# A change to a kernel

A Trainium2 kernel in raw Bass. Each change is traced through the code before it is run; then its result is given, and at the end why.

## The inputs

From the reference program:

~~~python
D_MODEL = 1024
BATCH = 1
SEQ = 256
DEPTH = 1
SB_HEADS = 8
SB_HEAD_DIM = 64
MLA_HEADS = 8
QK_NOPE_DIM = 64
QK_ROPE_DIM = 32
V_HEAD_DIM = 64
Q_LORA_RANK = 256
KV_LORA_RANK = 128
SB_WIDTH = SB_HEADS * SB_HEAD_DIM
MLA_WIDTH = MLA_HEADS * V_HEAD_DIM
D_MIX = SB_WIDTH + MLA_WIDTH
IN_COLS = 3 * SB_WIDTH + Q_LORA_RANK + KV_LORA_RANK + QK_ROPE_DIM
D_FF = 2816
CONV_WIDTH = 3
PLE_DIM = 256
Q_BLOCK = 128
ROPE_THETA = 10000.0
NORM_EPS = 1e-6
MAX_POS_OFFSET = 4096
CHUNK = 64
D_MIX_2 = D_MODEL
C_CONV = D_MIX_2 // 4
CONV_WIDTH_2 = 31
N_HEADS = 8
HEAD_DIM = 64
D_ATT = N_HEADS * HEAD_DIM
D_Q_LAT = 256
D_KV_LAT = 128
IDX_HEADS = 8
IDX_DIM = 64
TOPK_MAX = 256
C_POOL = D_MIX_2 // 4
POOL_WINDOWS = (2, 4, 8, 16)
POOL_GROUP = C_POOL // 4
N_GROUPS = 4
EXPERTS_PER_GROUP = 8
N_EXPERTS = N_GROUPS * EXPERTS_PER_GROUP
D_EXPERT = 512
MOE_BLOCK = 128
EPS = 1e-6
IN_SPLITS = (C_CONV, C_CONV, D_Q_LAT, D_KV_LAT, IDX_HEADS * IDX_DIM, IDX_DIM, IDX_HEADS, C_POOL)
def setup_inputs(seed=0):
    out = dict(first_inputs(seed))
    for name, value in second_inputs(seed + 1).items():
        if name != "x":
            out[name + "_2"] = value
    return out
def setup_inputs(seed=0):
    import zlib
    import numpy as np
    out = dict(_drawn_inputs(seed))
    spreads = {}
    factors = {'conv_b': 6.183,
     'g_ple_gate': 5.526,
     'b_ple_gate': 8.0,
     'norm1_g_2': 8.0,
     'conv_b_2': 52.749,
     'conv_ln_g_2': 8.0,
     'conv_ln_b_2': 50.986,
     'q_norm_g_2': 8.0,
     'kv_norm_g_2': 8.0,
     'w_uq_2': 3.159,
     'w_uk_2': 3.061,
     'pool_scale_2': 5.623,
     'norm2_g_2': 5.33,
     'router_g_b_2': 8.0,
     'router_e_b_2': 8.0}
    for name, (base, spread) in spreads.items():
        noise = np.random.default_rng([zlib.crc32(name.encode()), seed]).standard_normal(out[name].shape)
        drawn = base * np.exp(spread * noise) if base else spread * noise
        out[name] = __import__('jax').numpy.asarray(drawn.astype(out[name].dtype))
    for name, factor in factors.items():
        out[name] = (out[name] * factor).astype(out[name].dtype)
    return out
~~~

## The kernel

This version passes the check below. Parts that the changes do not touch are left out, as marked.

~~~python
import math
import concourse.bass as bass
from concourse import mybir
from contextlib import ExitStack
import numpy as np
F32 = mybir.dt.float32
F32R = mybir.dt.float32r
I32 = mybir.dt.int32
ALU = mybir.AluOpType
ACT = mybir.ActivationFunctionType
AX = mybir.AxisListType
S = 256
NE = 32
RING = 7
SLOT = 4096
EPS = 1e-6
BIG = 1e30
GONE = -3.4e38
OUTSIDE = -3.0e38
# ... lines 20 to 26 left out
NCOLS = 0
# ... lines 28 to 37 left out
class Queue:
    def __init__(self, sem, serial=False):
        self.sem, self.count, self.items, self.serial = sem, 0, [], serial
    def __call__(self, fn, *waits, inc=1):
        if self.serial and self.count:
            waits += ((self.sem, self.count),)
        waits = tuple(list(w) if isinstance(w, list) else w for w in waits)
        self.items.append((waits, fn, self.sem if inc else None, 1))
        self.count += 1 if inc else 0
        return (self.sem, self.count)
    def dma(self, fn, sem, value, *waits):
        self.items.append((waits, fn, sem, 16))
        return (sem, value)
    def emit(self, eng):
        seen = {}
        def wait(w):
# ... lines 54 to 59 left out
            sem, v = w
            if v > seen.get(id(sem), 0):
                eng.wait_ge(sem, v)
                seen[id(sem)] = v
        for waits, fn, sem, by in self.items:
            for w in waits:
                wait(w)
            ins = fn(eng)
            if sem is not None:
                ins.then_inc(sem, by)
def build(nc, A, out):
    with ExitStack() as ctx:
        def sb(name, shape, dt=F32):
            return ctx.enter_context(nc.sbuf_tensor(name, shape, dt))
        def sem(name):
            return ctx.enter_context(nc.semaphore(name))
        ring = sb("ring", [128, RING * SLOT])
        xT = sb("xT", [128, 2048])
        with nc.sbuf_tensor("fr_h", [128, 2048], F32R) as fr_h:
            pass
        hT = sb("hT", [128, 2048])
        sq = sb("sq", [128, 2048])
        yT = sb("yT", [128, 2048])
        with nc.sbuf_tensor("fr", [128, 17408], F32R) as fr:
            pass
        ar = sb("ar", [128, 17408])
# ... lines 86 to 88 left out
        rb = sb("rb", [128, 2, S])
        sd = sb("sd", [128, 2, S])
        misc = sb("misc", [128, 304])
        ps = ctx.enter_context(nc.psum_tensor("ps", [128, 8, 512], F32))
        pe, act, dve = (Queue(sem(f"s_{n}")) for n in ("pe", "act", "dve"))
        pool = Queue(sem("s_pool"), serial=True)
        sp = Queue(None)
        s_ring = [sem(f"s_ring{i}") for i in range(RING)]
        s_out = sem("s_out")
        def load(name, dst, src, *waits):
            return sp.dma(lambda e: e.dma_start(dst, src), sem(f"s_{name}"), 16, *waits)
        def col(name, k=0, n=1):
            o = COL[name][0] + k
            return cols[:, o:o + n]
# ... lines 103 to 105 left out
        def tile(buf, k, o=0):
            return buf[:, o + k * S:o + (k + 1) * S]
        def bank(b, lo=0, hi=512):
            return ps[:, b, lo:hi]
# ... lines 110 to 112 left out
        class Slot:
            def __init__(self, src, n, extra=None):
                if extra is not None:
                    name, places, waits = extra
                    self.i, self.parts, s_, lo = None, [], sem(f"s_{name}"), 0
                    for c, dst in enumerate(places):
                        hi = lo + dst.shape[1]
                        self.ready = sp.dma(lambda e, dst=dst, lo=lo, hi=hi: e.dma_start(dst, src[:, lo:hi]), s_, 16 * c + 16,
                                            waits)
                        self.parts.append((lo, hi, dst))
                        lo = hi
                    return
                i = turn[0] % RING
                turn[0] += 1
                self.i = i
                uses[i] += 1
                dst = self.mem = ring[:, i * SLOT:i * SLOT + n]
                self.ready = sp.dma(lambda e: e.dma_start(dst, src), s_ring[i], 16 * uses[i], freed[i])
            def ap(self, lo, n):
                if self.i is None:
                    for a, b, m in self.parts:
                        if a <= lo and lo + n <= b:
                            return m[:, lo - a:lo - a + n]
                return self.mem[:, lo:lo + n]
            def free(self, token):
                if self.i is not None:
                    freed[self.i] = token
        def stream(name, j, n=SLOT, extra=None):
            return Slot(A[name][j][:, 0:n], n, extra)
        read = [None] * 8
        nextb = [0]
        def take():
            b = nextb[0] % 8
            nextb[0] += 1
            return b
        def mm(o, l, r, start, stop, *waits, inc=0):
            return pe(lambda e: e.matmul(o, l, r, start=start, stop=stop, skip_group_check=True), *waits, inc=inc)
        def chain(o, pairs, *waits, first=True):
            n = len(pairs)
            for k, p in enumerate(pairs):
                t = mm(o, p[0], p[1], first and k == 0, k == n - 1, list(waits) if k == 0 else None,
                       p[2] if len(p) > 2 else None, inc=int(k == n - 1))
            return t
        def a_copy(o, i, *w, scale=1.0):
            return act(lambda e: e.activation(o, i, ACT.Copy, scale=scale), *w)
        def a_fn(o, i, f, *w, **kw):
            return act(lambda e: e.activation(o, i, f, **kw), *w)
        def v_copy(o, i, *w):
            return dve(lambda e: e.tensor_copy(o, i), *w)
        def v_tt(o, a, b, op, *w):
            return dve(lambda e: e.tensor_tensor(o, a, b, op), *w)
        def v_ts(o, a, s1, s2, op0, op1, *w):
            if op1 is None:
                return dve(lambda e: e.tensor_scalar(o, a, s1, None, op0), *w)
            return dve(lambda e: e.tensor_scalar(o, a, s1, s2, op0, op1), *w)
        def v_stt(o, a, s, b, op0, op1, *w):
            return dve(lambda e: e.scalar_tensor_tensor(out=o, in0=a, scalar=s, in1=b, op0=op0, op1=op1), *w)
        def p_tt(o, a, b, op, *w):
            return pool(lambda e: e.tensor_tensor(o, a, b, op), *w)
# ... lines 172 to 179 left out
        d_cols = load("cols", cols[:, 8:NCOLS], A["cols"][:, 8:NCOLS])
        d_con = load("con", con[:, :], A["con"])
        pos_i = ar[:, 15360:15360 + S].bitcast(I32)
        d_pos = load("pos", pos_i, A["pos"])
        ident, ntri, ones = cn("ident"), cn("ntri"), cn("ones")
        eps = misc[:, 0:1]
        t_eps = dve(lambda e: e.memset(misc[:, 0:1], EPS))
        def norm_scale(src, nt, dim, which, *waits, at=0, b=None):
            t = a_fn(sq[:, at:at + nt * S], src, ACT.Square, *waits)
            b = take() if b is None else b
            t = chain(bank(b, 0, S), [(ones, tile(sq, k, at)) for k in range(nt)], t, read[b], d_con)
            r = rb[:, which, :]
            t = a_fn(sd[:, which, :], bank(b, 0, S), ACT.Sqrt, t, t_eps, bias=eps, scale=1.0 / dim)
            read[b] = t
            return r, dve(lambda e: e.reciprocal(r, sd[:, which, :]), t)
        def apply_norm(dst, src, gain, nt, r, t_r, *waits, at=0):
            out_t = []
# ... lines 197 to 233 stand in the diff
        qn, kvn, cosT, sinT, rt = 12800, 13312, 13568, 13824, 14080
        cond, modp, pA, rxo = 15104, 6144, 16384, 17152
        oT = hT
        def wide(ap, n):
            return ap.rearrange("p (o t) -> p o t", o=1).broadcast_to([128, n, ap.shape[1]])
        def by(ap, n):
# ... lines 240 to 242 left out
        def spread_cond(*waits):
            c = ar[:, cond:cond + 256]
            t = pool(lambda e: e.memset(c, 0.0), *waits)
            t_cond.append(pool(lambda e: e.tensor_copy(by(c, 32)[:, :, 0], silu_c), t, t_silu))
# ... lines 247 to 251 left out
        th = []
# ... lines 253 to 256 left out
        def tiles_of(w, m, nt=8, ncol=512, width=128, src=None, toks=None, at=0):
            src, toks = (hT, th) if src is None else (src, toks)
            return [(w.ap(k * ncol + m, width), tile(src, k, at), toks[k]) for k in range(nt)]
# ... lines 260 to 268 left out
        for name, add, dst in (("sin", 0.0, sinT), ("cos", 0.25, cosT)):
# ... lines 270 to 317 left out
        read[1] = t_rc = v_ts(rcol, ps[:, 1, 0:2], 1.0 / 128, None, ALU.mult, None, t)
        def pair(buf, i, n=768):
            return ar[:, buf + (i % 2) * 768:buf + (i % 2) * 768 + n]
        def strict(ap, *w):
            v = ap.rearrange("p (h n) -> p h n", n=384)
            ts = []
# ... lines 324 to 377 left out
        mod = misc[:, 256:304]
        t_mod, part_of = [], {}
        def mod_slot(j):
            w = stream("modw", j)
            b = 4
            for k in range(8):
                q = 32 * (k % 4)
                t = mm(ps[q:q + 32, b, :], ar[:, cond + 32 * k:cond + 32 * k + 32], w.ap(k * 512, 512), k < 4, k >= 4,
                       w.ready, t_cond[-1], read[b], inc=int(k == 7))
            w.free(t)
            p = ar[:, modp + 512 * (j % 2):modp + 512 * (j % 2) + 512]
            read[b] = t = v_copy(p, bank(b), t, part_of.get(j - 2))
            part_of[j] = t
            if j not in (0, 8):
                mod_sum(j - 1)
        def mod_sum(j):
            p, mb = ar[:, modp + 512 * (j % 2):modp + 512 * (j % 2) + 512], 5
            for i in range(4):
                t = mm(ps[:, mb, i:i + 1], p[:, 128 * i:128 * i + 128], ones[:, 0:1], True, True,
                       part_of[j], read[mb], inc=int(i == 3))
            part_of[j] = t
            read[mb] = t = v_tt(mod[:, 4 * j:4 * j + 4], ps[:, mb, 0:4], col("mod_b", 4 * j, 4), ALU.add, t, d_cols)
            t_mod.append(t)
# ... lines 401 to 404 left out
        chain(bank(bq, 0, S), tiles_of(w, 0, ncol=448), w.ready, read[bq])
        t1 = chain(bank(bq, S, 512), tiles_of(w, 128, ncol=448))
        chain(bank(bk, 0, S), tiles_of(w, 256, ncol=448), read[bk])
# ... lines 408 to 410 left out
        read[bq] = t1 = v_tt(by(lat[:, 0:512], S), by(bank(bq), S), wide(rx0, 2), ALU.mult, t1, t_rx)
        read[bk] = tk = v_tt(lat[:, 512:768], bank(bk, 0, S), rx0, ALU.mult, t2)
# ... lines 413 to 416 left out
        read[bkr] = tb
# ... lines 418 to 433 left out
        r, t_r = norm_scale(lat[:, 0:512], 2, 256, 0, t1, b=4)
# ... lines 435 to 486 left out
        read[OB[1]] = a_copy(oT[:, 512:1024], bank(OB[1]), pv_done[3])
        t_osb.append(read[OB[1]])
        def softmax_heads(score_pair, mask_pair, scale, v, t_vv, bufs, small, fill=None):
# ... lines 490 to 492 left out
            def part1(i):
# ... lines 494 to 503 left out
                for par in range(2):
                    for lo, hi, c in ((0, 128, par), (128, 384, 2 + par)):
                        x = s[:, par * 384 + lo:par * 384 + hi]
                        te.append(a_fn(x, x, ACT.Exp, t3, bias=m[:, 4 + c:5 + c], scale=scale,
                                       accum_out=m[:, 8 + c:9 + c]))
# ... lines 509 to 551 left out
        small = misc[:, 16:48]
        tg = []
        def sb_group():
            r, t_r = norm_scale(oT[:, 0:1024], 4, 512, 0, t_osb, b=5)
            soft_tables()
            tg.extend(apply_norm(hT, hT, lambda k: col("g_grp", k), 4, r, t_r))
# ... lines 558 to 564 stand in the diff
                              ((yT[:, 0:768], yT[:, 768:1536]), (ar[:, pA:pA + 768], sq[:, 1280:2048])), small, mla_fill)):
# ... lines 566 to 618 stand in the diff
        def activate(j, bs, t):
            bufs = []
            for half in range(2):
                b, o, yu = bs[half], 1024 * (j % 2) + 512 * half, []
                for i in range(2):
                    f = 2 * j + i + 22 * half
                    y, u = yT[:, o + S * i:o + S * i + S], ps[:, b, S * i:S * i + S]
                    t1 = a_fn(y, u, ACT.Identity, t, conv_prev[j % 2], d_cols, scale=col("conv_w", 88 + f),
                              bias=col("conv_b", f))
# ... lines 628 to 642 left out
            yield
            t1 = split(g, fr[:, FH + 512 * j:FH + 512 * j + 512], fr[:, FL + 512 * j:FL + 512 * j + 512], p_tt, t1)
            conv_prev[j % 2] = t1
            t_f.extend([t1, t1])
        behind = None
        for j in range(11):
# ... lines 649 to 656 stand in the diff
                    mm(o, wh[:, c], xh, k == 0 and m % 2 == 0, False, t_w, tx[k], read[bs[m // 2]])
                    mm(o, wh[:, c], xl, False, False)
                    t = mm(o, wl[:, c], xh, False, k == 7, inc=int(m == 3))
                wp_free[i] = t
                if behind is not None and k >= 1:
# ... lines 662 to 747 stand in the diff
        rel, work, madd, p2, p4, p8, p16 = 8384, 9920, 10304, 10688, 11232, 11776, 12048
        pu, pmx, sA, wT, rwo, pwo, rbo, utri = 12320, 12864, 13376, 14912, 16448, 16736, 17244, 17280
        t_z = pool(lambda e: e.memset(ar[:, up:up + 576], 0.0), t_x)
# ... lines 751 to 763 stand in the diff
        read[0] = t_u = v_tt(upad[:, :, 30:286], by(bank(0), S), by(gate, S), ALU.mult, tg, t, t_z)
        acc = [ar[:, cacc + S * c:cacc + S * c + S] for c in range(2)]
        t_c = [v_ts(acc[0], upad[:, 0, 0:S], col("conv_k2", 0), col("conv_b2", 0), ALU.mult, ALU.add, t_u, d_cols)]
        for k in range(1, 31):
            t_c[0] = v_stt(acc[0], upad[:, 0, k:k + S], col("conv_k2", k), acc[0], ALU.mult, ALU.add, t_c[0])
        t_c.append(a_fn(acc[1], upad[:, 1, 0:S], ACT.Identity, t_u, d_cols, scale=col("conv_k2", 31), bias=col("conv_b2", 1)))
# ... lines 770 to 791 left out
        read[4] = t_ki = a_copy(ki[64:128, :], ps[0:64, 4, 0:S], t)
# ... lines 793 to 795 left out
        read[5] = t_wi = a_copy(wi, ps[:, 5, 0:16], t)
        t_sc = None
        t_relu = {}
        for i in range(4):
# ... lines 800 to 808 left out
            for par in range(2):
                h = 2 * i + par
                tn = []
                for lo, hi, c in ((0, 128, 0), (128, 384, 1)):
                    o = ar[:, score + lo:score + hi]
                    x = rl[:, par * 384 + lo:par * 384 + hi]
                    s_ = wi[:, 8 * c + h:8 * c + h + 1]
                    if h == 0:
                        tn.append(v_ts(o, x, s_, 0.0, ALU.mult, ALU.add, t, t_wi))
                    else:
                        tn.append(v_stt(o, x, s_, o, ALU.mult, ALU.add, t, t_sc))
# ... lines 820 to 840 stand in the diff
        w.free(t2)
        read[4] = t1 = a_copy(yT[:, 0:512], bank(4), t1)
        tq = a_fn(sq[:, 0:512], yT[:, 0:512], ACT.Square, t1)
        read[6] = tk = a_copy(yT[:, 512:768], bank(6, 0, S), t2)
        tk2 = a_fn(sq[:, 512:768], yT[:, 512:768], ACT.Square, tk)
        w_u = stream("win2", 3, 2048)
        for j in range(2):
            t = chain(bank(7, S * j, S * j + S), tiles_of(w_u, 128 * j, ncol=256), w_u.ready, read[7])
            if j == 0:
# ... lines 850 to 855 stand in the diff
        t_cq = []
        for k in range(2):
            t_cq.append(v_stt(tile(ar, k, cqn), tile(yT, k), col("q_norm", k), bank(5, 0, S), ALU.mult, ALU.mult, t, t1))
# ... lines 859 to 864 stand in the diff
        cvec = ar[:, cacc:cacc + 512]
        t_d = p_tt(by(cvec, S), by(cvec, S), wide(mu, 2), ALU.subtract, t)
        t_dq = a_fn(sq[:, 768:1280], cvec, ACT.Square, t_d)
        UQ, UK, UV, RW = 0, 1024, 2048, 2560
        w = stream("wsm2", 0, 3104)
        t_qu, t_qa = [], []
# ... lines 871 to 891 left out
        rw, pw = ar[:, rwo:rwo + 288], ar[:, pwo:pwo + 256]
        pool(lambda e, w=w: e.tensor_copy(rw, w.mem[:, RW:RW + 288]), w.ready)
        t_rw = pool(lambda e, w=w: e.tensor_copy(pw, w.mem[:, RW + 288:RW + 544]), w.ready)
        w.free([t, t_rw])
        t = over_rows(1, rc, t_rc, read[1])
        read[1] = t_dn = v_tt(by(cvec, S), by(cvec, S), wide(bank(1, 0, S), 2), ALU.mult, t, t_d)
# ... lines 898 to 919 stand in the diff
        t4 = p_tt(pview(p4, 2)[:, :, 16:272], pview(p2, 2)[:, :, 16:272], pview(p2, 2)[:, :, 14:270], ALU.add, t2)
        q4 = pview(p4, 2)[:, 1:2, :]
        t8 = p_tt(pview(p8, 1)[:, :, 16:272], q4[:, :, 16:272], q4[:, :, 12:268], ALU.add, t4)
        q8 = pview(p8, 1)
        t16 = p_tt(pview(p16, 1)[:, :, 16:272], q8[:, :, 16:272], q8[:, :, 8:264], ALU.add, t8)
        tpm = []
        for lo, src, c in ((0, p2, 0), (64, p4, 0), (0, p8, 1), (64, p16, 1)):
# ... lines 927 to 932 left out
        gc = misc[:, 48:56]
# ... lines 934 to 954 left out
        def wout2(i, ks, last=False):
# ... lines 956 to 992 left out
        tt, t_lg, sqd = [], None, []
# ... lines 994 to 1049 left out
        read[LG] = t
        gm, goh, t, t_gm = first_max(lg[:, :, 0:4], 4, t)
        dg = alloc(4)
        t_dg = v_tt(dg, lg[:, :, 0:4], bc(gm, 4), ALU.subtract, t_gm)
        t_dg = a_fn(dg, dg, ACT.Exp, t_dg)
# ... lines 1055 to 1095 left out
        t1 = dve(lambda e: e.tensor_reduce(gs[:, :, 0], dg, AX.X, ALU.add), t_dg)
# ... lines 1097 to 1100 left out
        t1 = v_stt(den, de, 1.0, gs, ALU.add, ALU.mult, t1, t2)
        t1 = dve(lambda e: e.reciprocal(den, den), t1)
        v_tt(oh2, oh2, bc(de, 8), ALU.mult, t2, t_oh2, t)
        gat = alloc(8)
        t2 = v_tt(gat, oh1, oh2, ALU.add, (dve.sem, dve.count))
# ... lines 1106 to 1111 left out
        read[rk] = t
# ... lines 1113 to 1167 left out
        for g in range(NE // 4):
# ... lines 1169 to 1172 left out
            for hbk in range(2):
                for s_ in range(4):
                    j = 12 * g + 4 * hbk + s_
                    w = stream("exps", j, extra=more.get(j))
                    for kk_ in range(2):
                        k = 2 * s_ + kk_
                        for q in range(4):
                            t = mm(ps[32 * q:32 * q + 32, hbk, :], sq[:, x0 + 128 * k + 32 * q:x0 + 128 * k + 32 * q + 32],
                                   w.ap(1024 * q + 512 * kk_, 512), k == 0, k == 7, w.ready, t_xg[g], read[hbk],
                                   inc=int(kk_ == 1 and q == 3))
                    w.free(t)
                if hbk == 0:
                    t_sl = a_fn(ar[:, sl:sl + 512], W1, ACT.Silu, t, t_av, p_w2)
                    read[0] = t_sl
# ... lines 1187 to 1194 stand in the diff
            for k in range(4):
                t = pe(lambda e, k=k: e.transpose(ps[:, 0, 128 * k:128 * k + 128], ar[:, av + 128 * k:av + 128 * k + 128], ident),
                       t_av, read[0], inc=int(k == 3))
            p_aT = t
            read[0] = t_aT = a_copy(ar[:, aT:aT + 512], bank(0), t, p_w2)
            for j in range(2):
                t = pe(lambda e, j=j, g=g: e.transpose(ps[:, 1, 128 * j:128 * j + 128], choice(SG, g)[:, j, :], ident),
# ... lines 1202 to 1225 left out
        others = [Queue(sem(f"o_{n}")) for n in ("pe", "act", "dve")]
        o_ring = [sem(f"o_ring{i}") for i in range(RING)]
        def overflow(pe, act, dve, sp):
# ... lines 1229 to 1235 left out
            def omm(o, l, r, start, stop, *waits, inc=0):
                return pe(lambda e: e.matmul(o, l, r, start=start, stop=stop, skip_group_check=True), *waits, inc=inc)
# ... lines 1238 to 1248 left out
            for n in range(4):
# ... lines 1250 to 1253 left out
                for c in range(4):
                    k = 4 * (n % 2) + c
                    o, x = hT[:, k * S + 128 * (n // 2):k * S + 128 * (n // 2) + 128], ps[:, n, 128 * c:128 * c + 128]
                    t_gT = rd[n] = act(lambda e, o=o, x=x, k=k: e.activation(o, x, ACT.Identity, scale=gc[:, k:k + 1],
                                                                          bias=sh[:, k:k + 1]), t)
            t_gr, t_gb, t_a2, t_sl = [None] * 2, [None] * 2, [None] * 2, [None] * 2
            for ex in range(NE):
# ... lines 1261 to 1282 left out
                for m in range(4):
# ... lines 1284 to 1288 left out
                    t1 = dve(lambda e, s2=s2, a_=a_, m=m, c=c: e.tensor_tensor(a_, s2, ps[:, 2 + m // 2, c:c + S], ALU.mult), t1, t_a2[p])
# ... lines 1290 to 1313 left out
        ends = [(q.sem, q.count) for q in (pe, act, dve, pool)]
# ... lines 1315 to 1322 left out
                with e.If_ne(reg, 0):
                    for s_, n in ends:
                        e.wait_ge(s_, n)
                    over.emit(e)
                    e.wait_ge(*t_end)
            mine.items.append(((), run, None, 0))
# ... lines 1329 to 1334 stand in the diff
                i = 2 * j + n
                t_sq[j, n] = a_fn(hT[:, 512 * i:512 * i + 512], bank(YB[i]), ACT.Square, t_sum[j, n], accum_out=part[:, i:i + 1])
        for j in range(2):
            t = v_tt(whole[:, j:j + 1], part[:, 2 * j:2 * j + 1], part[:, 2 * j + 1:2 * j + 2], ALU.add, t_sq[j, 0], t_sq[j, 1])
            t = a_fn(whole[:, 2 + j:3 + j], whole[:, j:j + 1], ACT.Sqrt, t, t_eps, bias=eps, scale=1.0 / 1024)
            r = whole[:, 4 + j:5 + j]
# ... lines 1341 to 1349 left out
        def _(e):
# ... lines 1351 to 1353 left out
        def _(e):
            pe.emit(e)
        @block.vector
        def _(e):
            dve.emit(e)
        @block.scalar
        def _(e):
            act.emit(e)
        @block.gpsimd
        def _(e):
# ... lines 1364 to 1375 left out
    return out
def lay_out(I):
    L = {k: np.asarray(v) for k, v in I.items()}
    for k in L:
        if L[k].ndim > 1 and L[k].shape[0] == 1 and k not in ("x", "p", "positions", "c_2"):
            L[k] = L[k][0]
# ... lines 1382 to 1387 stand in the diff
    parts = {
        "g_pre_mix": c128(L["g_pre_mix"]), "g_q_lat": c128(L["g_q_lat"]), "g_kv_lat": c128(L["g_kv_lat"]),
        "g_grp": np.concatenate([c128(L["g_grp_sb"]), c128(L["g_grp_mla"])], 1),
        "g_post_mix": c128(L["g_post_mix"]), "g_pre_ffn": c128(L["g_pre_ffn"]),
        "conv_w": np.concatenate([c128(L["conv_w"][i]) for i in range(3)], 1), "conv_b": c128(L["conv_b"]),
        "g_post_ffn": c128(L["g_post_ffn"]), "g_ple_gate": c128(L["g_ple_gate"]), "b_ple_gate": c128(L["b_ple_gate"]),
# ... lines 1394 to 1408 left out
        for half in range(2):
# ... lines 1410 to 1444 left out
    for g in range(4):
        lo = 64 * (g % 2)
# ... lines 1447 to 1451 left out
    for i, nm in enumerate(("exp_w1_2", "exp_w3_2")):
# ... lines 1453 to 1471 left out
~~~

## The check

Each version is built for the chip and then run in the instruction-level simulator with its race detector on. The run must end, and the outputs must be finite and agree with the reference within bounds. A version can fail by a data race, a semaphore race, a deadlock, NaN or inf, wrong values, a read of memory that it has not written, or a refusal by the build. The simulator fills memory that was never written with NaN and refuses most reads of bytes that still belong to an earlier tile.

## Change 1, to the kernel above

~~~diff
--- before.py
+++ after.py
@@ -197,37 +197,6 @@
             for k in range(nt):
                 out_t.append(v_stt(tile(dst, k, at), tile(src, k), gain(k), r, ALU.mult, ALU.mult, t_r, d_cols, *waits))
             return out_t
-        class Norm:
-            def __init__(self, which, b):
-                self.which, self.b, self.n, self.t = which, b, 0, None
-                a_fn(misc[:, 2:3], eps, ACT.Sqrt, t_eps)
-            def square(self, i, src, *waits):
-                return a_fn(sq[:, i * 512:(i + 1) * 512], src, ACT.Square, self.t if i == 0 else None, *waits)
-            def add(self, i, tok):
-                for n in range(2):
-                    k = 2 * i + n
-                    self.t = mm(bank(self.b, 0, S), ones, tile(sq, k), k == 0, k == 7, tok, read[self.b] if k == 0 else None,
-                                d_con, inc=int(n == 1))
-            def end(self):
-                r, d = rb[:, self.which, :], sd[:, self.which, :]
-                read[self.b] = t = a_fn(d, bank(self.b, 0, S), ACT.Sqrt, self.t, t_eps, bias=eps, scale=1.0 / 1024)
-                return r, dve(lambda e: e.reciprocal(r, d), t)
-        def residual(src_banks, gain, r, t_r, nb, fill=()):
-            nx = Norm(1, nb)
-            out, sqd = [], []
-            for i, b in enumerate(src_banks):
-                for n in range(2):
-                    t = v_stt(tile(yT, 2 * i + n), bank(b, n * S, n * S + S), gain(2 * i + n), r, ALU.mult, ALU.mult, t_r, d_cols)
-                read[b] = t
-                o, y = xT[:, i * 512:(i + 1) * 512], yT[:, i * 512:(i + 1) * 512]
-                t = p_tt(o, o, y, ALU.add, t)
-                out.append(t)
-                sqd.append(nx.square(i, o, t))
-            for j in fill:
-                mod_slot(j)
-            for i in range(4):
-                nx.add(i, sqd[i])
-            return out, nx.end()
         qT, kT, vS = 0, 1024, 2048
         sA, sB, wT = 3072, 4608, 6144
         qm, km, vm = 7680, 9728, 11776
@@ -558,7 +527,7 @@
         def mla_fill(i):
             if i == 1:
                 sb_group()
-            elif i < 6:
+            else:
                 mod_slot(i - (i > 1))
         t_om = []
         for j, t in enumerate(softmax_heads(mla_scores, mla_mask, 96 ** -0.5, vm, t_vm,
@@ -566,53 +535,121 @@
             o = oT[:, 1024 + 512 * j:1536 + 512 * j]
             read[OB[j]] = a_copy(o, bank(OB[j]), t)
             t_om.append(a_fn(sq[:, 512 * j:512 * j + 512], o, ACT.Square, read[OB[j]], tg))
+        def row_scale(b, nt, at, dim, c, *waits):
+            for j in range(2):
+                for k in range(nt):
+                    o = at + k * S + 128 * j
+                    t = mm(ps[:, b, j:j + 1], sq[:, o:o + 128], ones[:, 0:1], j == 0 and k == 0, k == nt - 1, *waits,
+                           inc=int(j == 1 and k == nt - 1))
+            return row_root(b, dim, c, t)
+        def row_root(b, dim, c, t):
+            m = misc[:, c:c + 4]
+            read[b] = t = a_fn(m[:, 0:2], ps[:, b, 0:2], ACT.Sqrt, t, t_eps, bias=eps, scale=1.0 / dim)
+            return m[:, 2:4], dve(lambda e: e.reciprocal(m[:, 2:4], m[:, 0:2]), t)
+        def over_rows(b, r, *waits):
+            for j in range(2):
+                t = mm(bank(b, 128 * j, 128 * j + 128), r[:, j:j + 1].broadcast_to([128, 128]), ident, True, True, *waits, inc=j)
+            return t
+        part, fac, mt, dg = misc[:, 56:60], misc[:, 72:78], yT, rb[:, 0, :]
+        def token_square(j, n, src, *waits):
+            i = 2 * j + n
+            return a_fn(sq[:, 512 * i:512 * i + 512], src, ACT.Square, *waits, accum_out=part[:, i:i + 1])
+        def token_diagonal(j, *waits, beside=None):
+            t = v_tt(fac[:, j:j + 1], part[:, 2 * j:2 * j + 1], part[:, 2 * j + 1:2 * j + 2], ALU.add, *waits)
+            if beside:
+                beside()
+            t = a_fn(fac[:, 2 + j:3 + j], fac[:, j:j + 1], ACT.Sqrt, t, t_eps, bias=eps, scale=1.0 / 1024)
+            t = dve(lambda e: e.reciprocal(fac[:, 4 + j:5 + j], fac[:, 2 + j:3 + j]), t)
+            return v_ts(dg[:, 128 * j:128 * j + 128], ident, fac[:, 4 + j:5 + j], None, ALU.mult, None, t, d_con)
+        def leave(j, n, b, t, t_sq, t_mt, t_dg, *waits):
+            i = 2 * j + n
+            t_sq[j, n] = token_square(j, n, bank(b), t)
+            def copy():
+                read[b] = t_mt[j, n] = v_copy(mt[:, 512 * i:512 * i + 512], bank(b), t_sq[j, n], *waits)
+            if n:
+                t_dg[j] = token_diagonal(j, t_sq[j, 0], t_sq[j, 1], beside=copy)
+            else:
+                copy()
+        def to_features(j, TB, *waits):
+            out = []
+            for k in range(8):
+                b = TB[k // 2]
+                o = (k % 2) * S + 128 * j
+                t = mm(bank(b, o, o + 128), mt[:, 1024 * j + 128 * k:1024 * j + 128 * k + 128], dg[:, 128 * j:128 * j + 128], True, True,
+                       read[b] if j == 0 else None, *waits, inc=k % 2)
+                out += [t] if k % 2 else []
+            return out
+        def add_turned(TB, gain, tt):
+            out = []
+            for k in range(8):
+                b, x = TB[k // 2], tile(xT, k)
+                t = v_stt(x, bank(b, (k % 2) * S, (k % 2) * S + S), gain(k), x, ALU.mult, ALU.add, tt[0][k // 2], tt[1][k // 2], d_cols)
+                read[b] = t
+                out.append(t)
+            return out
+        def x_square(i, tx_):
+            return a_fn(sq[:, i * 512:(i + 1) * 512], xT[:, i * 512:(i + 1) * 512], ACT.Square, tx_[2 * i + 1])
+        def x_sums(i, b, tok):
+            for k in (2 * i, 2 * i + 1):
+                for j in range(2):
+                    o = k * S + 128 * j
+                    t = mm(ps[:, b, j:j + 1], sq[:, o:o + 128], ones[:, 0:1], k == 0 and j == 0, k == 7, tok,
+                           read[b] if k == 0 and j == 0 else None, inc=int(k % 2 == 1 and j == 1))
+            return t
         w_o = [stream("wo", j) for j in range(2)]
-        nm = Norm(0, 7)
-        def wo_half(half, tok, i):
-            w = w_o[i // 2]
-            for n in range(2):
-                for k in range(4 * half, 4 * half + 4):
-                    t = mm(bank(i, n * S, n * S + S), w.ap(k * 512 + 256 * (i % 2) + 128 * n, 128), tile(hT, k),
-                           k == 0 and n == 0, k == 7, w.ready, tok[k], read[i], inc=int(n == 1 and k == 4 * half + 3))
+        def wo_part(j, n, ks):
+            for k in ks:
+                o = k * S + 128 * j
+                t = mm(bank(2 * j + n), hT[:, o:o + 128], w_o[n].ap(k * 512, 512), k == 0, k == 7, w_o[n].ready, tg[k],
+                       read[2 * j + n], inc=int(k == ks[-1]))
             return t
-        for i in range(4):
-            wo_half(0, tg, i)
-            if i == 0:
-                t = chain(bank(5, 0, S), [(ones, tile(sq, k), t_om[k // 2]) for k in range(4)], read[5])
-                read[5] = t = a_fn(sd[:, 1, :], bank(5, 0, S), ACT.Sqrt, t, t_eps, bias=eps, scale=1.0 / 512)
-                r = rb[:, 1, :]
-                t_r = dve(lambda e, r=r: e.reciprocal(r, sd[:, 1, :]), t)
-                for k in range(4, 8):
-                    tg.append(v_stt(tile(hT, k), tile(hT, k), col("g_grp", k), r, ALU.mult, ALU.mult, t_r, t_om))
-        banks, sqd = (0, 1, 2, 3), None
-        for i in range(4):
-            t = wo_half(1, tg, i)
-            w_o[i // 2].free(t)
-            if sqd is not None:
-                nm.add(i - 1, sqd)
-            sqd = nm.square(i, bank(i), t, tg)
-        nm.add(3, sqd)
-        r, t_r = nm.end()
-        nextb[0] = 0
-        t_x, (r, t_r) = residual(banks, lambda k: col("g_post_mix", k), r, t_r, 6, fill=(5, 6, 7))
-        mod_sum(7)
+        for n in range(2):
+            for j in range(2):
+                wo_part(j, n, range(4))
+                if (j, n) == (0, 0):
+                    t = chain(bank(5, 0, S), [(ones, tile(sq, k), t_om[k // 2]) for k in range(4)], read[5])
+                    read[5] = t = a_fn(sd[:, 1, :], bank(5, 0, S), ACT.Sqrt, t, t_eps, bias=eps, scale=1.0 / 512)
+                    r = rb[:, 1, :]
+                    t_r = dve(lambda e, r=r: e.reciprocal(r, sd[:, 1, :]), t)
+                    for k in range(4, 8):
+                        tg.append(v_stt(tile(hT, k), tile(hT, k), col("g_grp", k), r, ALU.mult, ALU.mult, t_r, t_om))
         XH, XL, FH, FL, WP = 0, 2048, 4096, 9728, 15360
         def split(src, hi, lo, low, *waits):
             t = a_copy(hi, src, *waits)
             return low(lo, src, hi.bitcast(F32), ALU.subtract, t)
-        wp_n, wp_free = [0], [None] * 4
+        wp_n, wp_free, t_oT = [0], [None] * 4, []
         def weight_parts(src, low, *waits):
             i = wp_n[0] % 4
             wp_n[0] += 1
             buf, o = (fr, WP + 1024 * i) if i < 2 else (fr_h, 1024 * (i - 2))
             h, l = buf[:, o:o + 512], buf[:, o + 512:o + 1024]
-            return i, h, l, split(src, h, l, low, wp_free[i], tx if i >= 2 else None, *waits)
-        tx = []
+            return i, h, l, split(src, h, l, low, wp_free[i], t_oT if i >= 2 else None, *waits)
         w_up = stream("wup", 0)
         ahead = [weight_parts(w_up.ap(512 * k, 512), p_tt, w_up.ready, t_om) for k in range(2)]
-        th = apply_norm(hT, xT, lambda k: col("g_pre_ffn", k), 8, r, t_r)
+        t_sq, t_mt, t_dg = {}, {}, {}
+        for n in range(2):
+            for j in range(2):
+                t = wo_part(j, n, range(4, 8))
+                leave(j, n, 2 * j + n, t, t_sq, t_mt, t_dg)
+            w_o[n].free(t)
+        t_oT.append(t)
+        ahead += [weight_parts(w_up.ap(512 * k, 512), p_tt, w_up.ready) for k in range(2, 4)]
+        TB = (6, 7, 0, 1)
+        tt = [to_features(j, TB, t_dg[j], t_mt[j, 0], t_mt[j, 1]) for j in range(2)]
+        t_x = add_turned(TB, lambda k: col("g_post_mix", k), tt)
+        sqd = [x_square(i, t_x) for i in range(4)]
+        mod_slot(6)
+        for i in range(4):
+            t = x_sums(i, 2, sqd[i])
+        r, t_r = row_root(2, 1024, 116, t)
+        t = over_rows(3, r, t_r, read[3])
+        mod_slot(7)
+        mod_sum(7)
+        tx = []
         for k in range(8):
-            tx.append(split(tile(hT, k), tile(fr, k, XH), tile(fr, k, XL), v_tt, th[k], tg))
+            th = v_stt(tile(yT, k), tile(xT, k), col("g_pre_ffn", k), bank(3, 0, S), ALU.mult, ALU.mult, t, tt)
+            tx.append(split(tile(yT, k), tile(fr, k, XH), tile(fr, k, XL), v_tt, th))
+        read[3] = th
         t_f = []
         FB = (0, 1, 4, 5)
         conv_prev = [None, None]
@@ -649,8 +686,8 @@
             w = stream("wup", j) if j else w_up
             bs = [FB[(2 * j + half) % 4] for half in range(2)]
             for k in range(8):
-                i, wh, wl, t_w = (ahead[k] if j == 0 and k < 2 else
-                                  weight_parts(w.ap(512 * k, 512), p_tt if k % 4 == 3 else v_tt, w.ready))
+                i, wh, wl, t_w = (ahead[k] if j == 0 and k < 4 else
+                                  weight_parts(w.ap(512 * k, 512), p_tt if k % 4 == 3 or (j == 0 and k % 2) else v_tt, w.ready))
                 for m in range(4):
                     o, c = bank(bs[m // 2], (m % 2) * S, (m % 2) * S + S), slice(128 * m, 128 * m + 128)
                     xh, xl = tile(fr, k, XH), tile(fr, k, XL)
@@ -662,86 +699,112 @@
                     next(behind, None)
             w.free(t)
             behind = activate(j, bs, t)
-        DB = (4, 5, 6, 7)
-        nm, sqd = Norm(0, 0), []
-        for j in range(6):
-            nk = 4 if j < 5 else 2
-            w = stream("wdown", j, nk * 1024)
-            for k in range(nk):
-                f = 4 * j + k
-                fh, fl = tile(fr, f, FH), tile(fr, f, FL)
-                for m in range(8):
-                    if m % 4 == 0:
-                        i, wh, wl, t_w = weight_parts(w.ap(k * 1024 + 128 * m, 512), p_tt if k == 3 and m else v_tt, w.ready)
-                    o, c = ps[:, DB[m // 2], (m % 2) * S:(m % 2) * S + S], slice(128 * (m % 4), 128 * (m % 4) + 128)
-                    mm(o, wh[:, c], fh, f == 0 and m % 2 == 0, False, t_w, t_f[f], read[DB[m // 2]])
-                    mm(o, wh[:, c], fl, False, False)
-                    t = mm(o, wl[:, c], fh, False, f == 21, inc=int(m % 4 == 3 or (f == 21 and m % 2 == 1)))
-                    if m % 4 == 3:
-                        wp_free[i] = t
-                        next(behind, None)
-                    if f == 21 and m % 2 == 1:
-                        sqd.append(nm.square(m // 2, bank(DB[m // 2]), t))
-            w.free(t)
+        t_up = t
+        DB = {(0, 0): 2, (0, 1): 3, (1, 0): 6, (1, 1): 7}
+        w_d = [stream("wdown", i, (4 if i < 5 else 2) * 1024) for i in range(6)]
+        pT, eT, brow = 0, 512, 2560
+        d_p = sp.dma(lambda e: e.dma_start(ar[:, pT:pT + 512], A["pT"]), sem("s_p"), 16, t_up)
+        d_b = sp.dma(lambda e: e.dma_start(ar[:, brow:brow + 1024], A["brow"]), sem("s_b"), 16, t_up)
+        def down_parts(f, n):
+            return weight_parts(w_d[f // 4].ap((f % 4) * 1024 + 512 * n, 512), p_tt if f % 4 == 3 and n else v_tt, w_d[f // 4].ready)
+        def down(f, j, n, wh, wl, t_w):
+            fh, fl = (fr[:, o + S * f + 128 * j:o + S * f + 128 * j + 128] for o in (FH, FL))
+            o = bank(DB[j, n])
+            mm(o, fh, wh, f == 0, False, t_w, t_f[f], read[DB[j, n]])
+            mm(o, fh, wl, False, False)
+            return mm(o, fl, wh, False, f == 21, inc=1)
+        t_sq, t_mt, t_dg = {}, {}, {}
+        for f in range(20):
+            for n in range(2):
+                i, wh, wl, t_w = down_parts(f, n)
+                for j in range(2):
+                    t = down(f, j, n, wh, wl, t_w)
+                wp_free[i] = t
+                next(behind, None)
+            if f % 4 == 3:
+                w_d[f // 4].free(t)
+            if f == 8:
+                a_fn(misc[:, 2:3], eps, ACT.Sqrt, t_eps)
+        for n in range(2):
+            wps = [down_parts(f, n) for f in (20, 21)]
+            for j in range(2):
+                for f, (i, wh, wl, t_w) in zip((20, 21), wps):
+                    wp_free[i] = t = down(f, j, n, wh, wl, t_w)
+                leave(j, n, DB[j, n], t, t_sq, t_mt, t_dg, conv_prev)
+        w_d[5].free(t)
+        t_down = t
+        spread_cond(t)
+        w_p = stream("wple", 0, 2048)
+        t_e = {}
+        def embed(j, n):
+            b = 4 + j
+            t = chain(bank(b), [(ar[:, pT + k * S + 128 * j:pT + k * S + 128 * j + 128], w_p.ap(k * 1024 + 512 * n, 512))
+                                for k in range(2)], w_p.ready, d_p, read[b])
+            o = eT + 1024 * j + 512 * n
+            read[b] = t_e[j, n] = a_copy(ar[:, o:o + 512], bank(b), t)
+            return t
+        embed(0, 0)
+        TB = (0, 1, 2, 3)
+        tt = [to_features(j, TB, t_dg[j], t_mt[j, 0], t_mt[j, 1]) for j in range(2)]
+        t_x = add_turned(TB, lambda k: col("g_post_ffn", k), tt)
+        th = [a_fn(tile(hT, k), tile(xT, k), ACT.Copy, t_x[k], t_down, scale=col("g_ple_gate", k)) for k in range(8)]
+        embed(1, 0)
+        embed(0, 1)
+        w_p.free(embed(1, 1))
+        sqd = [x_square(i, t_x) for i in range(4)]
+        mod_slot(8)
+        ZB = {(0, 0): 6, (1, 0): 7, (0, 1): 0, (1, 1): 1}
+        t_gz, t_sq, t_dg = {}, {}, {}
+        w = stream("wgate", 0)
+        for k in range(8):
+            for j in range(2):
+                o = k * S + 128 * j
+                t_gz[j, 0] = mm(bank(ZB[j, 0]), hT[:, o:o + 128], w.ap(k * 512, 512), k == 0, k == 7, w.ready, th[k],
+                               read[ZB[j, 0]], inc=int(k == 7))
+            if k == 3:
+                for i in range(4):
+                    t = x_sums(i, 3, sqd[i])
+                r3, t_r3 = row_root(3, 1024, 120, t)
+        w.free(t_gz[1, 0])
+        w = stream("wgate", 1)
+        for j in range(2):
+            for k in range(8):
+                o = k * S + 128 * j
+                t = mm(bank(ZB[j, 1]), hT[:, o:o + 128], w.ap(k * 512, 512), k == 0, k == 7, w.ready, read[ZB[j, 1]], inc=int(k == 7))
+            t_gz[j, 1] = t
+        w.free(t)
+        for n in range(2):
+            for j in range(2):
+                b, i = ZB[j, n], 2 * j + n
+                y, g = mt[:, 512 * i:512 * i + 512], ar[:, eT + 512 * i:eT + 512 * i + 512]
+                read[b] = t = v_stt(y, bank(b), r3[:, j:j + 1], ar[:, brow + 512 * n:brow + 512 * n + 512], ALU.mult, ALU.add,
+                                    t_gz[j, n], t_r3, d_b, tt)
+                t = a_fn(y, y, ACT.Sigmoid, t)
+                if n and j:
+                    a_fn(misc[:, 2:3], eps, ACT.Sqrt, t_eps)
+                t_mt[j, n] = v_tt(y, y, g, ALU.mult, t, t_e[j, n])
+                t_sq[j, n] = token_square(j, n, y, t_mt[j, n])
+                if n:
+                    t_dg[j] = token_diagonal(j, t_sq[j, 0], t_sq[j, 1])
+        mod_slot(9)
+        TB = (2, 3, 6, 7)
+        tt = [to_features(j, TB, t_dg[j], t_mt[j, 0], t_mt[j, 1]) for j in range(2)]
+        t_x = add_turned(TB, lambda k: col("g_post_ple", k), tt)
+        sqd = [x_square(i, t_x) for i in range(4)]
+        mod_slot(10)
         for i in range(4):
-            nm.add(i, sqd[i])
-        r, t_r = nm.end()
-        spread_cond(t)
-        t_x, (r, t_r) = residual(DB, lambda k: col("g_post_ffn", k), r, t_r, 1, fill=(8, 9, 10, 11))
-        mod_sum(11)
-        th = apply_norm(hT, xT, lambda k: col("g_ple_gate", k), 8, r, t_r)
-        pT, eT = 0, 512
-        d_p = sp.dma(lambda e: e.dma_start(ar[:, pT:pT + 512], A["pT"]), sem("s_p"), 16, t)
-        w = stream("wple", 0, 2048)
-        nextb[0] = 0
-        t_e = []
-        for i in range(4):
-            b = take()
-            for n in range(2):
-                t = chain(bank(b, n * S, n * S + S), [(w.ap(k * 1024 + 256 * i + 128 * n, 128), tile(ar, k, pT)) for k in range(2)],
-                          w.ready, d_p, read[b])
-            read[b] = a_copy(ar[:, eT + 512 * i:eT + 512 * i + 512], bank(b), t)
-            t_e.append(read[b])
-        w.free(t)
-        nm = Norm(0, 5)
-        banks, ts, sqd, tts = [], [], None, []
-        for j in range(2):
-            w = stream("wgate", j)
-            for i in range(2):
-                b = take() % 4
-                chain(bank(b, 0, S), tiles_of(w, 256 * i), w.ready, read[b])
-                t = chain(bank(b, S, 512), tiles_of(w, 256 * i + 128))
-                c = 2 * j + i
-                for n in range(2):
-                    t1 = a_fn(tile(yT, 2 * c + n), bank(b, n * S, n * S + S), ACT.Sigmoid, t, bias=col("b_ple_gate", 2 * c + n))
-                read[b] = t1
-                y = yT[:, 512 * c:512 * c + 512]
-                t1 = v_tt(y, y, ar[:, eT + 512 * c:eT + 512 * c + 512], ALU.mult, t1, t_e[c])
-                tts.append(t1)
-                if sqd is not None:
-                    nm.add(c - 1, sqd)
-                sqd = nm.square(c, y, t1)
-            w.free(t)
-        nm.add(3, sqd)
-        r, t_r = nm.end()
-        nx, t_x = Norm(1, 6), []
-        for i in range(4):
-            for n in range(2):
-                k = 2 * i + n
-                t = v_stt(tile(yT, k), tile(yT, k), col("g_post_ple", k), r, ALU.mult, ALU.mult, t_r, tts)
-            o, y = xT[:, i * 512:(i + 1) * 512], yT[:, i * 512:(i + 1) * 512]
-            t = p_tt(o, o, y, ALU.add, t)
-            t_x.append(t)
-            nx.add(i, nx.square(i, o, t))
-        r_x = nx.end()
-        def modulated(part_scale, part_shift, gain, r_x):
+            t = x_sums(i, 2, sqd[i])
+        r, t_r = row_root(2, 1024, 124, t)
+        t_over = over_rows(3, r, t_r, read[3])
+        mod_slot(11)
+        def modulated(part_scale, part_shift, gain):
             gc = misc[:, 64:72]
             t_g = v_stt(gc, mod[:, 8 * part_scale:8 * part_scale + 8], 1.0, col(gain, 0, 8), ALU.add, ALU.mult, t_mod)
-            r, t_r = r_x
-            th = apply_norm(hT, xT, lambda k: gc[:, k:k + 1], 8, r, t_r, t_g)
             o = []
             for k in range(8):
-                o.append(v_ts(tile(hT, k), tile(hT, k), mod[:, 8 * part_shift + k:8 * part_shift + k + 1], None, ALU.add, None, th[k]))
+                t = v_stt(tile(hT, k), tile(xT, k), gc[:, k:k + 1], bank(3, 0, S), ALU.mult, ALU.mult, t_over, t_g, t_gz[1, 1])
+                o.append(a_fn(tile(hT, k), tile(hT, k), ACT.Identity, t, bias=mod[:, 8 * part_shift + k:8 * part_shift + k + 1]))
+            read[3] = t
             return o
         up, cacc, ctmp, qi, kiT, wiT = 0, 576, 1088, 1600, 2624, 2880
         cqn, ckvn, qu, qabs, vd, score = 3136, 3648, 3904, 4928, 6976, 8000
@@ -751,13 +814,15 @@
         t_z3 = pool(lambda e: e.memset(ar[:, p2:pu + 544], 0.0), t_x)
         ut = ar[:, utri:utri + 128]
         t_ut = p_tt(ut, ones, ntri, ALU.add, t_x)
-        th = modulated(1, 0, "norm1_g", r_x)
+        th = modulated(1, 0, "norm1_g")
         w = stream("win2", 0)
-        chain(bank(0, 0, S), tiles_of(w, 0), w.ready, read[0])
-        chain(bank(0, S, 512), tiles_of(w, 128))
-        chain(bank(1, 0, S), tiles_of(w, 256), read[1])
-        t = chain(bank(1, S, 512), tiles_of(w, 384))
+        for k in range(8):
+            for m in range(4):
+                b = m // 2
+                t = mm(bank(b, (m % 2) * S, (m % 2) * S + S), w.ap(512 * k + 128 * m, 128), tile(hT, k), k == 0 and m % 2 == 0, k == 7,
+                       w.ready, th[k], read[b], inc=int(k == 7 and m == 3))
         w.free(t)
+        mod_sum(11)
         gate = ar[:, ctmp:ctmp + 512]
         read[1] = tg = a_fn(gate, bank(1), ACT.Sigmoid, t, t_x)
         upad = ar[:, up:up + 572].rearrange("p (c t) -> p c t", t=286)
@@ -820,21 +885,22 @@
                 t_sc = tn
             t_relu[i] = t_sc
         taps(29, 31)
-        def row_scale(b, nt, at, dim, c, *waits):
-            for j in range(2):
-                for k in range(nt):
-                    o = at + k * S + 128 * j
-                    t = mm(ps[:, b, j:j + 1], sq[:, o:o + 128], ones[:, 0:1], j == 0 and k == 0, k == nt - 1, *waits,
-                           inc=int(j == 1 and k == nt - 1))
-            return row_root(b, dim, c, t)
-        def row_root(b, dim, c, t):
-            m = misc[:, c:c + 4]
-            read[b] = t = a_fn(m[:, 0:2], ps[:, b, 0:2], ACT.Sqrt, t, t_eps, bias=eps, scale=1.0 / dim)
-            return m[:, 2:4], dve(lambda e: e.reciprocal(m[:, 2:4], m[:, 0:2]), t)
-        def over_rows(b, r, *waits):
-            for j in range(2):
-                t = mm(bank(b, 128 * j, 128 * j + 128), r[:, j:j + 1].broadcast_to([128, 128]), ident, True, True, *waits, inc=j)
-            return t
+        sc = ar[:, score:score + 384]
+        far = ar[0:64, score:score + 384].rearrange("p (c t) -> p c t", t=64)[:, 1:6:4, :]
+        t = dve(lambda e: e.memset(far, OUTSIDE), t_sc)
+        wk = ar[:, work:work + 384]
+        t = v_copy(wk, sc, t)
+        tw = [t, t]
+        m8 = misc[:, 96:112]
+        def top_rounds(n):
+            for _ in range(n):
+                for c, (lo, hi) in enumerate(((0, 128), (128, 384))):
+                    x, m = wk[:, lo:hi], m8[:, 8 * c:8 * c + 8]
+                    tw[c] = dve(lambda e, x=x, m=m: e.max(m, x), tw[c])
+                for c, (lo, hi) in enumerate(((0, 128), (128, 384))):
+                    x, m = wk[:, lo:hi], m8[:, 8 * c:8 * c + 8]
+                    tw[c] = dve(lambda e, x=x, m=m: e.match_replace(x, m, x, GONE), tw[c])
+        top_rounds(4)
         for j in range(2):
             t1 = chain(bank(4, S * j, S * j + S), tiles_of(w, 128 + 128 * j), read[4])
         t2 = chain(bank(6, 0, S), tiles_of(w, 384), read[6])
@@ -850,6 +916,7 @@
                 rq, t_rq = row_scale(5, 2, 0, 256, 116, tq, read[5])
                 rk_, t_rk = row_scale(0, 1, 512, 128, 120, tk2, read[0])
         w_u.free(t)
+        top_rounds(3)
         puv = ar[:, pu:pu + 544].rearrange("p (c t) -> p c t", t=272)
         read[7] = t_pu = a_copy(puv[:, :, 16:272], by(bank(7), S), t, t_z3)
         t = over_rows(5, rq, t_rq, read[5])
@@ -859,6 +926,9 @@
         read[5] = t_cq[-1]
         t = over_rows(0, rk_, t_rk, read[0])
         read[0] = t_ckv = v_stt(ar[:, ckvn:ckvn + S], yT[:, 512:768], col("kv_norm"), bank(0, 0, S), ALU.mult, ALU.mult, t, tk)
+        top_rounds(1)
+        ma = ar[:, madd:madd + 384]
+        t_ma = v_ts(ma, wk, -3.3e38, -BIG, ALU.is_ge, ALU.mult, tw)
         t_mu = chain(bank(1, 0, S), [(ones, tile(ar, k, cacc)) for k in range(2)], t_c, read[1])
         mu = rb[:, 0, :]
         read[1] = t = a_copy(mu, bank(1, 0, S), t_mu, scale=1.0 / 256)
@@ -898,22 +968,6 @@
         t_mix = []
         for c in range(2):
             t_mix.append(a_fn(tile(yT, c), acc[c], ACT.Silu, t_dn, t_cq, scale=col("ln_g", c), bias=col("ln_b", c)))
-        sc = ar[:, score:score + 384]
-        far = ar[0:64, score:score + 384].rearrange("p (c t) -> p c t", t=64)[:, 1:6:4, :]
-        t = dve(lambda e: e.memset(far, OUTSIDE), t_sc)
-        wk = ar[:, work:work + 384]
-        t = v_copy(wk, sc, t)
-        tw = [t, t]
-        m8 = misc[:, 96:112]
-        for rnd in range(8):
-            for c, (lo, hi) in enumerate(((0, 128), (128, 384))):
-                x, m = wk[:, lo:hi], m8[:, 8 * c:8 * c + 8]
-                tw[c] = dve(lambda e, x=x, m=m: e.max(m, x), tw[c])
-            for c, (lo, hi) in enumerate(((0, 128), (128, 384))):
-                x, m = wk[:, lo:hi], m8[:, 8 * c:8 * c + 8]
-                tw[c] = dve(lambda e, x=x, m=m: e.match_replace(x, m, x, GONE), tw[c])
-        ma = ar[:, madd:madd + 384]
-        t_ma = v_ts(ma, wk, -3.3e38, -BIG, ALU.is_ge, ALU.mult, tw)
         def pview(o, c):
             return ar[:, o:o + 272 * c].rearrange("p (c t) -> p c t", t=272)
         t2 = p_tt(pview(p2, 2)[:, :, 16:272], puv[:, :, 16:272], puv[:, :, 15:271], ALU.add, t_pu)
@@ -1187,8 +1241,6 @@
             t_used[g] = t
             if g == 0:
                 over_tokens()
-            if g == NE // 4 - 1:
-                a_fn(misc[:, 2:3], eps, ACT.Sqrt)
             read[1] = t_av = v_tt(ar[:, av:av + 512], ar[:, sl:sl + 512], W2_, ALU.mult, t, t_sl, p_aT)
             if g + 1 < NE // 4:
                 gather(g + 1)
@@ -1329,6 +1381,7 @@
         for mine, over in ((pe, o_pe), (act, o_act), (dve, o_dve), (sp, o_sp)):
             branch(mine, over)
         part, whole = misc[:, 116:120], misc[:, 120:126]
+        act(lambda e: e.preload_act_table_set("sqrt_and_others"), inc=0)
         t_sq = {}
         for n in range(2):
             for j in range(2):
@@ -1382,6 +1435,7 @@
     A = {}
     A["xT"] = _feat(L["x"][0])
     A["pT"] = _feat(L["p"][0, 0])
+    A["brow"] = np.ascontiguousarray(np.broadcast_to(L["b_ple_gate"].reshape(1, 1024), (128, 1024)))
     A["pos"] = np.ascontiguousarray(np.broadcast_to(L["positions"].astype(np.int32).reshape(1, S), (128, S)))
     def c128(v):
         return v.reshape(-1, 128).T
~~~

### Trace

1. Hunks in order.
   - `Norm` and `residual` go.
   - `mla_fill` widens to `else`.
   - The helpers `row_scale`, `over_rows`, `token_*`, `leave`, `to_features`, `add_turned` and `x_sums` arrive. They use misc 56:60, 72:78 and 116:128, with yT as `mt` and rb[:,0] as `dg`.
   - Wo goes token-major on banks 0-3, then is turned into banks 6,7,0,1.
   - The up projection reads normalised yT, and four weight parts are made ahead.
   - Wdown goes token-major on banks 2,3,6,7, with all six streams opened first.
   - PLE: embeddings on 4,5, gate on 6,7,0,1, turned into 2,3,6,7; new `brow` DMA.
   - `modulated` reads bank 3, win2 runs k-outer, and `mod_sum(11)` comes later.
   - The top-k rounds move up and split 4+3+1.
   - The tail gets a table preload. `lay_out` gets `brow`.

2. Wo. `wo_part(j,n,ks)` writes bank 2j+n with start at k==0 only. Trips k=0..3 leave four open groups, each in its own bank, and k=4..7 continue them. Does a start in one bank clear another? The Trainium skill (PSUM) limits the clear to one 2 KiB bank, so no. Output is [token, feature]. The slot layout k*512 matches the old index k*512+256*(i%2)+128n.

3. `leave`: ACT squares the bank after `t`, then `v_copy` waits `t_sq[j,n]` and becomes `read[b]`. The two readers of one bank are therefore ordered. For n=1, `token_diagonal` waits both squares, and the copy sits between add and sqrt. The last diagonal write waits for the reciprocal.

4. `to_features`: out = mt.T @ diag, giving feature by token. Each 128-column region is one start/stop matmul, so cleared bits harm nothing. For k=0..7, inc is 0,1,0,1, giving four tokens, and `tt[j][k//2]` picks the bank's own. j=0 waits `read[b]`; j=1 follows on PE before `add_turned` reads. The DVE read waits both j. Banks 6,7,0,1: 0 and 1 carry the copy's token from `leave`.

5. Is `dg` rewritten while PE reads it? The second diagonal waits squares that wait down matmuls issued after the first turn. MATMULs complete in program order by the skill's TensorE page. The third waits squares behind gate matmuls. Closed by `t_sq`.

6. Weight parts 2,3 land in fr_h, the hT bytes. `t_oT.append(t)` holds the last Wo matmul and precedes the two calls. Each wait list is copied at the call, after the append. x halves now come from yT, whose earlier PE reads are covered by `tt` on the `v_stt`. `activate` writes yT only after an up matmul, which waited `tx`.

7. `x_sums`: k=0,j=0 starts bank 2. Column 1 then finds clear bits and overwrites; later k add. The last is k=7,j=1. `row_root` gives misc 118:120 and `over_rows` spreads it over bank 3. `mod_slot(6)` and `mod_slot(7)` use banks 4,5 and modp 6144..7167. FH reaches those bytes at j=4, long after PE read them.

8. `mla_fill`: i=6 gives slot 5. Whether i=7 also occurs is in left-out lines; it would only recompute slot 6's columns.

9. Ring: six `wdown` streams fill six of seven slots, and `wple` takes the seventh. Each takes `freed[i]` at creation. All `wup`, `wo` and `modw` slots were freed in Python order before. `mod_slot(8)` reuses w_d[0], freed at f=3; the gates reuse w_d[1], w_d[2], freed at f=7, 11. Can SP block? The streams wait on up matmuls, which depend on loads issued earlier. No cycle forms.

10. Down: f=0 starts banks 2,3,6,7; FB holds 0,1,4,5, so activation reads are disjoint. The three products fh·wh, fh·wl, fl·wh match the old ones. Forty `next` calls cover the last generator, before f=20 needs its `t_f`. Final trips hold two parts of four, each freed by the j=1 token. `leave` adds `conv_prev` for yT.

11. ar 0..3583 takes pT, eT and brow over XH/XL. Both DMAs wait `t_up`, the last up matmul, and eT copies follow an embed matmul. hT is rewritten after `t_down`. `spread_cond(t)` waits the last down matmul before overwriting FL's tail.

12. Gate: z = (x·gain)@W times r per token; `r3[:, j:j+1]` and the row bias fit the token layout. Bank 3's sums interleave with banks 6,7 only. `v_stt` reads one PSUM operand, writes yT after `tt`, and waits `d_b`. `tt` is a list of lists; the old `chain(..., t_c, read[1])` already wraps a list in a list, so nested waits are accepted. y*g waits `t_e[j,n]`.

13. Next block: pool memsets over 0..575 wait `t_x`, which follows the eT reads. `modulated` waits `t_gz[1,1]` before writing hT. win2 opens banks 0 and 1 once each at m%2==0; the other half overwrites on clear bits. `mod_sum(11)` reads 6656..7167 before results landing in qabs/vd are computed, and `modulated` needs only slots 0..3.

14. Top-k: work 9920..10303 lies past rel 8384..9919 and before madd. `far` waits `t_sc`. Eight rounds remain, each max and replace waiting on `tw[c]`. `t` is reassigned, but `t_pu` takes the later chain's `t`.

15. misc 56:60, 72:78 and 116:128 avoid 16:48, 64:72, 96:112 and 256:304. `fac` is read late inside a lambda; no printed line rebinds it. The preload has `inc=0` and no operands. Later use of `Norm` would be in left-out lines.

16. Forecast: no fault stands. The riskiest access is PE reading `dg` and yT while later phases refill them; the waits on `t_sq` and `tt` close it. Residual doubt is the preload call and left-out uses of the new misc columns.

Verdict before the run: it passes the check (chance of passing: 78 in 100).

### Result

The version passed the check.

## Why change 1 passed

A near version failed with a data race:

~~~text
PsumBankConflict: PSUM bank conflict (core 0): Activation READ(ps) and the earlier DVE READ(ps) both use PSUM bank 0, partitions 0-31, and nothing orders them: the earlier instruction is DVE instruction #120 and engine Activation is only synchronized with DVE instructions through #119.
Prior Instruction I-8925 : DVE TensorCopy wait:S[s_pe]>=98 out=[dt.float32@yT_set:[[2048, 128], [1, 512]]] in=[dt.float32@ps_set:[[4096, 128], [1, 512]]]  update:S[s_dve]++1
[cut]
~~~

From that version to this one:

~~~diff
--- before.py
+++ after.py
@@ -555,9 +555,20 @@
             i = 2 * j + n
             return a_fn(sq[:, 512 * i:512 * i + 512], src, ACT.Square, *waits, accum_out=part[:, i:i + 1])
-        def token_diagonal(j, *waits):
+        def token_diagonal(j, *waits, beside=None):
             t = v_tt(fac[:, j:j + 1], part[:, 2 * j:2 * j + 1], part[:, 2 * j + 1:2 * j + 2], ALU.add, *waits)
+            if beside:
+                beside()
             t = a_fn(fac[:, 2 + j:3 + j], fac[:, j:j + 1], ACT.Sqrt, t, t_eps, bias=eps, scale=1.0 / 1024)
             t = dve(lambda e: e.reciprocal(fac[:, 4 + j:5 + j], fac[:, 2 + j:3 + j]), t)
             return v_ts(dg[:, 128 * j:128 * j + 128], ident, fac[:, 4 + j:5 + j], None, ALU.mult, None, t, d_con)
+        def leave(j, n, b, t, t_sq, t_mt, t_dg, *waits):
+            i = 2 * j + n
+            t_sq[j, n] = token_square(j, n, bank(b), t)
+            def copy():
+                read[b] = t_mt[j, n] = v_copy(mt[:, 512 * i:512 * i + 512], bank(b), t_sq[j, n], *waits)
+            if n:
+                t_dg[j] = token_diagonal(j, t_sq[j, 0], t_sq[j, 1], beside=copy)
+            else:
+                copy()
         def to_features(j, TB, *waits):
             out = []
@@ -619,11 +630,6 @@
         for n in range(2):
             for j in range(2):
-                i = 2 * j + n
                 t = wo_part(j, n, range(4, 8))
-                t_mt[j, n] = v_copy(mt[:, 512 * i:512 * i + 512], bank(i), t)
-                t_sq[j, n] = token_square(j, n, bank(i), t)
-                read[i] = [t_mt[j, n], t_sq[j, n]]
-                if n:
-                    t_dg[j] = token_diagonal(j, t_sq[j, 0], t_sq[j, 1])
+                leave(j, n, 2 * j + n, t, t_sq, t_mt, t_dg)
             w_o[n].free(t)
         t_oT.append(t)
@@ -709,11 +715,4 @@
             return mm(o, fl, wh, False, f == 21, inc=1)
         t_sq, t_mt, t_dg = {}, {}, {}
-        def down_out(j, n, t):
-            b, i = DB[j, n], 2 * j + n
-            t_mt[j, n] = v_copy(mt[:, 512 * i:512 * i + 512], bank(b), t, conv_prev)
-            t_sq[j, n] = token_square(j, n, bank(b), t)
-            read[b] = [t_mt[j, n], t_sq[j, n]]
-            if n:
-                t_dg[j] = token_diagonal(j, t_sq[j, 0], t_sq[j, 1])
         for f in range(20):
             for n in range(2):
@@ -732,5 +731,5 @@
                 for f, (i, wh, wl, t_w) in zip((20, 21), wps):
                     wp_free[i] = t = down(f, j, n, wh, wl, t_w)
-                down_out(j, n, t)
+                leave(j, n, DB[j, n], t, t_sq, t_mt, t_dg, conv_prev)
         w_d[5].free(t)
         t_down = t
~~~

The easiest break is two engines reading one finished bank. `leave` first queues `token_square(j, n, bank(b), t)` on Activation. It then queues `v_copy(mt[:, 512 * i:512 * i + 512], bank(b), t_sq[j, n], *waits)` on DVE. The wait on `t_sq[j, n]` orders the reads, and the copy's token becomes `read[b]`, so the next writer follows both.

The near version gave copy and square only the matmul token `t`, apart from `conv_prev` on the down copy. Its message shows a DVE TensorCopy from `ps` to `yT` waiting only for `s_pe>=98`, and an unordered Activation read of bank 0. The Wo loop is the likely site: it uses `bank(i)` with i from 0 to 3, while `DB` holds 2, 3, 6 and 7. The Activation read is likely the square of that bank. Listing both tokens in `read[i]` protected the next writer, not one reader from the other.

The deciding rule is in the message and in the Trainium skill's PSUM page: two different engines on one bank and quadrant collide, and ScalarE reads against VectorE reads raised the error on all 20 of 20 executes. For n=1, `beside=copy` puts the copy between the add and the root while keeping that wait.

On a chip. No chip run of this version is shown, and a pass in the simulator leaves that open.

The trace in hindsight. The forecast was right. Step 3 decided it: it saw that the copy waits for the square and that `read[b]` takes the copy's token. Step 16 ranked reuse of `dg` and yT above this, though the near run failed on the bank readers. Step 8 is false in "it would only recompute slot 6's columns": `mod_slot(6)` calls `mod_sum(5)`, which writes mod columns 20:24, slot 5's. The printed `mod_slot` shows this; only whether i=7 occurs rests on left-out lines, as does step 10's claim that forty `next` calls finish the last generator. The pass settles, for the simulator, the doubts about the preload call, the fill count and the new misc columns.

To carry over. When a change makes Activation and DVE both read one PSUM bank and quadrant, check that one reader is ordered after the other, as by a wait on the other's token. A shared wait on the matmul, or a later writer that waits for both readers, does not order the two reads.
